# A change to a kernel

A Trainium2 kernel in Tile. Each change is traced through the code before it is run; then its result is given, and at the end why.

## The inputs

From the reference program:

~~~python
D_MODEL = 1024
BATCH = 1
SEQ = 256
DEPTH = 2
HEAD_DIM = 64
D_MIX = D_MODEL
N_HEADS_A = 4
N_HEADS_B = 4
N_HEADS_C = D_MIX // HEAD_DIM - N_HEADS_A - N_HEADS_B
ROPE_DIM = HEAD_DIM // 4
ROPE_THETA = 500000.0
MOBA_BLOCK = 256
MOBA_TOPK = 3
DSA_TOPK = 256
IDX_HEADS = 8
IDX_DIM = 64
Q_BLOCK = 128
D_FF = 2816
N_MOD = 9
RMS_EPS = 1e-6
NEG = -1e30
SPLIT_SIZES = (N_HEADS_A * HEAD_DIM, N_HEADS_A * HEAD_DIM, N_HEADS_A * HEAD_DIM,
               N_HEADS_B * HEAD_DIM, N_HEADS_B * HEAD_DIM, N_HEADS_B * HEAD_DIM,
               IDX_HEADS * IDX_DIM, IDX_DIM, IDX_HEADS,
               N_HEADS_C * HEAD_DIM, N_HEADS_C * HEAD_DIM, N_HEADS_C * HEAD_DIM)
D_IN = sum(SPLIT_SIZES)
DEPTH_2 = 4
N_MIXERS = 3
N_A = (DEPTH_2 + 2) // 3
N_B = (DEPTH_2 + 1) // 3
N_C = DEPTH_2 // 3
EPS = 1e-6
CONV_W = 4
N_MEM = 256
M_D_INNER = 2 * D_MODEL
M_HEAD_DIM = 64
M_HEADS = M_D_INNER // M_HEAD_DIM
M_GROUPS = 8
M_STATE = 128
M_IN = M_D_INNER + M_CONV_DIM + M_HEADS
def setup_inputs(seed=0):
    out = dict(first_inputs(seed))
    for name, value in second_inputs(seed + 1).items():
        if name != "x":
            out[name + "_2"] = value
    return out
def setup_inputs(seed=0):
    import zlib
    import numpy as np
    out = dict(_drawn_inputs(seed))
    spreads = {}
    factors = {'qk_g': 8.0,
     'out_g': 3.321,
     'ln_xattn_2': 8.0,
     'ln_mem_2': 8.0,
     'ln_ffn_2': 2.743,
     'm_conv_b_2': 6.522,
     'm_d_2': 4.96,
     'm_norm_w_2': 3.453,
     'h_lower_bounds_2': 8.0,
     'h_norm_w_2': 7.475,
     'g_a_log_2': 2.693,
     'g_norm_w_2': 8.0,
     'f_conv_b_2': 8.0}
    for name, (base, spread) in spreads.items():
        noise = np.random.default_rng([zlib.crc32(name.encode()), seed]).standard_normal(out[name].shape)
        drawn = base * np.exp(spread * noise) if base else spread * noise
        out[name] = __import__('jax').numpy.asarray(drawn.astype(out[name].dtype))
    for name, factor in factors.items():
        out[name] = (out[name] * factor).astype(out[name].dtype)
    return out
~~~

## The kernel

This version passes the check below. Parts that the changes do not touch are left out, as marked.

~~~python
from contextlib import ExitStack, contextmanager
import numpy as np
import concourse.bass as bass
import concourse.tile as tile
from concourse import mybir
F32 = mybir.dt.float32
F32R = mybir.dt.float32r
BF16 = mybir.dt.bfloat16
AF = mybir.ActivationFunctionType
OP = mybir.AluOpType
AX = mybir.AxisListType
PSUM = bass.MemoryType.PSUM
P = 128
T = 256
D = 1024
KC = D // P
FF = 2816
DEPTH = 2
DEPTH2 = 4
EPS = 1e-6
BIG = -1e30
COLS = [
# ... lines 23 to 28 left out
NMEM = 32
COFF, NCOL = {}, 0
# ... lines 31 to 33 left out
CONSTS = ["ident", "upper", "lstrict", "ntri", "tri64", "ctri64", "block64", "supper"]
# ... lines 35 to 56 left out
def _prepare(i):
    i = {k: np.ascontiguousarray(np.asarray(v)) for k, v in i.items()}
    def cols(a):
        return a.reshape(-1, P).T
    def pad(a):
        out = np.zeros((a.shape[0], P), a.dtype)
        out[:, : a.shape[1]] = a
        return out.T
    def pad32(a):
        out = np.zeros((a.shape[0], P), a.dtype)
        out[:, 32 : 32 + a.shape[1]] = a
        return out.T
    def up(w, order=None):
        lead, n = w.shape[:-2], w.shape[-1]
        w = w.reshape(-1, KC, P, n // P, P)
        if order is not None:
            w = w[:, :, :, order]
        nb = w.shape[3]
        w = w.reshape(-1, KC, P, nb // 2, 2 * P).transpose(0, 3, 2, 1, 4)
        return np.ascontiguousarray(w).reshape(*lead, nb // 2, P, KC * 2 * P)
    def down(w):
        lead, k = w.shape[:-2], w.shape[-2]
        w = w.reshape(-1, k // 256, 2, P, D).transpose(0, 1, 3, 2, 4)
        return np.ascontiguousarray(w).reshape(*lead, k // 256, P, 2 * D)
    def wide(w):
        lead, n = w.shape[:-2], w.shape[-1]
        w = w.reshape(-1, 2, 4, P, n).transpose(0, 1, 3, 2, 4)
        return np.ascontiguousarray(w).reshape(*lead, 2, P, 4 * n)
    def flat(w):
        lead, n = w.shape[:-2], w.shape[-1]
        w = w.reshape(-1, KC, P, n).transpose(0, 2, 1, 3)
        return np.ascontiguousarray(w).reshape(*lead, P, KC * n)
# ... lines 89 to 139 left out
def _shape_like(prepared):
    return {k: v.shape for k, v in prepared.items()}
class Normed:
    def __init__(self, net, e, sums, cols=False, out=None):
        self.net, self.e, self.sums, self.cols, self.out, self.r, self.then = net, e, sums, cols, out, None, None
    def finish(self):
        self.r = self.net.rstd(self.sums, self.cols, self.out)
        if self.then is not None:
            self.then()
class Net:
    def __init__(self, tc, a, out):
        self.tc, self.nc, self.a, self.out = tc, tc.nc, a, out
        self.es = ExitStack()
        pool = lambda name, bufs, **k: self.es.enter_context(tc.tile_pool(name=name, bufs=bufs, **k))
# ... lines 154 to 167 left out
    def phase(self, name):
        before = self.tp
        with self.tc.tile_pool(name=self.name(name), bufs=2, reuse_waits="tile") as p:
            self.tp = p
            yield
        self.tp = before
    def name(self, s):
        self.n += 1
        return f"{s}{self.n}"
    def t(self, shape, tag, dtype=F32, bufs=None, pool=None):
        pool = pool or self.tp
        k = {} if bufs is None else {"bufs": bufs}
        return pool.tile(list(shape), dtype, tag=tag, name=self.name(tag), **k)
    def bank(self, tag, bufs):
        return self.ps.tile([P, 512], F32, tag=tag, name=self.name(tag), bufs=bufs)
    def acc_bank(self):
        return self.bank("acc", 4)
    def up_bank(self):
        return self.bank("up", 2)
    def ms_bank(self):
        return self.bank("ms", 2)
    def col(self, name, k=0, w=1):
        o = COFF[name] + k
        return self.cols[:, o : o + w]
    def split(self, src, hi, lo, engine=None):
        a = self.nc.scalar.activation(hi, src, AF.Copy)
        return a, (engine or self.nc.vector).tensor_tensor(lo, src, hi.bitcast(F32), op=OP.subtract)
    def slab(self, src, n=2048):
        w = self.t([P, 2048], "w", pool=self.wp)[:, :n]
        if not self.first:
            self.nc.sync.dma_start(w, src)
        hi = self.t([P, 2048], "wh", F32R, pool=self.sp)[:, :n]
# ... lines 200 to 211 left out
    def up_slab(self, src):
        h, l = self.slab(src)
        return h.rearrange("p (k n) -> p k n", k=KC), l.rearrange("p (k n) -> p k n", k=KC)
    def down_slab(self, src):
        h, l = self.slab(src)
        return h.rearrange("p (k n) -> p k n", k=2), l.rearrange("p (k n) -> p k n", k=2)
    def mm(self, out, lhsT, rhs, start, stop):
        self.link(self.nc.tensor.matmul(out, lhsT=lhsT, rhs=rhs, start=start, stop=stop, skip_group_check=True))
    def link(self, ins):
        if self.chain:
            self.after(ins, self.linked)
        self.linked = ins
    @contextmanager
    def chained(self):
        before, self.chain = self.chain, True
        yield
        self.chain = before
    def mm3(self, out, a, b, start, stop):
        self.mm(out, a[0], b[0], start, False)
        self.mm(out, a[0], b[1], False, False)
        self.mm(out, a[1], b[0], False, stop)
    def transpose(self, out, src, n=P):
        self.link(self.nc.tensor.transpose(out, src, self.ident[:n, :n]))
    def rsqrt(self, out, src, scale):
        self.act(out, src, AF.Ln, bias=self.eps, scale=scale)
        self.act(out, out, AF.Exp, scale=-0.5)
    def newton(self, r, src, scale, n):
        nc = self.nc
        v, w = self.t([P, n], "nwv"), self.t([P, n], "nww")
        nc.vector.tensor_scalar(v, src, scale, EPS, op0=OP.mult, op1=OP.add)
        nc.vector.tensor_tensor(w, r, r, op=OP.mult)
        nc.vector.tensor_tensor(w, w, v, op=OP.mult)
        nc.vector.tensor_scalar(w, w, -0.5, 1.5, op0=OP.mult, op1=OP.add)
        nc.vector.tensor_tensor(r, r, w, op=OP.mult)
    def after(self, ins, before):
        if before is not None:
            self.tc.add_manual_dep(
                ins.ins, before.ins.name,
                mybir.DependencyInfo(mybir.DependencyClass.NoSync, mybir.DependencyReason.DATA), reason="order",
            )
        return ins
    def act(self, out, src, func, **k):
        name = "silu_and_others" if func == AF.Silu else "natural_log_exp_and_others"
        if name != self.table:
            self.loaded = self.nc.scalar.preload_act_table_set(name)
            for ins in self.used:
                self.after(self.loaded, ins)
            self.table, self.used = name, []
        self.used.append(self.after(self.nc.scalar.activation(out, src, func, **k), self.loaded))
    def silu(self, out, src, bias=0.0):
        self.act(out, src, AF.Silu, bias=bias)
    def load_cols(self):
        k = COFF["ln_mem"] + NMEM
        self.nc.sync.dma_start(self.cols[:, k:], self.a["cols"][:, k:])
    def load_first(self):
        self.cols = self.cp.tile([P, NCOL], F32, name="cols")
        k = COFF["ln_mem"] + NMEM
        self.nc.sync.dma_start(self.cols[:, :k], self.a["cols"][:, :k])
    def tables(self):
        self.x = None
        self.memr, self.memr_tile = None, self.cp.tile([P, T + 2], F32, name="memr")
        self.keys = [self.dp.tile([P, KC * T], F32, name=f"memk{i}") for i in range(DEPTH2)]
        self.values = [self.dp.tile([P, 2 * D], F32, name=f"memv{i}") for i in range(DEPTH2)]
    def load_x(self):
        self.x = self.cp.tile([P, KC, T], F32, name="xT")
        self.nc.sync.dma_start(self.x, self.a["xT"].rearrange("p (k t) -> p k t", k=KC))
    def start_consts(self):
        nc, c = self.nc, self.cp
        self.ones = c.tile([P, P], F32, name="ones")
        nc.vector.memset(self.ones, 1.0)
        self.nones = c.tile([P, P], F32, name="nones")
        nc.vector.memset(self.nones, -1.0)
        self.eps = c.tile([P, 1], F32, name="eps")
        nc.vector.memset(self.eps, EPS)
        self.one = c.tile([P, 1], F32, name="one")
        nc.vector.memset(self.one, 1.0)
        self.silu_c = None
        self.mod = c.tile([P, DEPTH, 72], F32, name="mod")
        self.modA = c.tile([P, DEPTH, 3, 8], F32, name="modA")
        self.modG = c.tile([P, DEPTH, 3, 8], F32, name="modG")
    def load_consts(self):
        nc, a, c = self.nc, self.a, self.cp
        nk = len(CONSTS) * P
        k = c.tile([P, nk + 64], F32, name="consts")
# ... lines 296 to 299 left out
        self.qkg = c.tile([P, DEPTH, 4, 64], F32, name="qkg")
        nc.sync.dma_start(self.qkg, a["qkg"].rearrange("p (l k d) -> p l k d", l=DEPTH, k=4))
        self.identb = c.tile([P, P], BF16, name="identb")
        nc.vector.tensor_copy(self.identb, self.ident)
        self.causb = c.tile([P, P], BF16, name="causb")
# ... lines 305 to 307 left out
        self.strictb = c.tile([P, P], BF16, name="strictb")
# ... lines 309 to 346 left out
    def run_side(self, n=1):
        for _ in range(n):
            if self.side:
                self.ada_slab(*self.side.pop(0))
    def need(self, l, chunk):
        while any(s[0] == l and s[1] // 4 == chunk for s in self.side):
            self.run_side()
    def mod_cols(self, l, i):
        nc = self.nc
        self.need(l, 3 * i)
        self.need(l, 3 * i + 1)
        m = self.mod[:, l].rearrange("p (i j n) -> p i j n", i=3, j=3)
        A = self.modA[:, l, i]
        nc.vector.scalar_tensor_tensor(
            A, m[:, i, 1], 1.0, self.col("norm_g", (l * 3 + i) * 8, 8), op0=OP.add, op1=OP.mult
        )
        return A, m[:, i, 0]
    def mod_gate(self, l, i, f):
        self.need(l, 3 * i + 2)
        m = self.mod[:, l].rearrange("p (i j n) -> p i j n", i=3, j=3)
        if f == 1.0:
            return m[:, i, 2]
        G = self.modG[:, l, i]
        self.nc.vector.tensor_scalar(G, m[:, i, 2], f, None, op0=OP.mult)
        return G
# ... lines 372 to 386 left out
    def sums_of(self, x):
        q = None
        for b in range(4):
            q = self.square_sums(b, x, q)
        return q
    def rstd(self, parts, cols=False, r=None):
        n = T + 2 if cols else T
        ss = self.ms_bank()[:, :n]
        for k, v in enumerate(parts):
            self.mm(ss[:, :T], self.ones, v, k == 0, k == 2)
        if cols:
            for t in range(2):
                for k, v in enumerate(parts):
                    self.mm(ss[:, T + t : T + t + 1], v[:, t * P : (t + 1) * P], self.ones[:, :1], False, k == 2)
        r = (self.t([P, T + 2], "nr", pool=self.hp) if r is None else r)[:, :n]
        self.rsqrt(r, ss, 1.0 / D)
        return r
# ... lines 404 to 419 left out
    def norm(self, gain, cols=False):
        e = [self.t([P, KC, T], "h" + k, F32R, pool=self.hp) for k in "hl"]
        return Normed(self, e, self.parts_of(self.x, gain, *e), cols)
    def norm_shift(self, gain, shift):
        nc, x = self.nc, self.x
        self.ep = self.tc.tile_pool(name=self.name("early"), bufs=1, side="right", reuse_waits="tile")
# ... lines 426 to 431 left out
        def rest():
            for n in range(KC):
                y = self.t([P, T], "hy", pool=self.hp, bufs=2)
                z = self.t([P, T], "hz")
                (nc.gpsimd if n % 3 else nc.vector).tensor_tensor(z, x[:, n], e.r, op=OP.mult)
                nc.scalar.activation(y, z, AF.Identity, bias=shift[:, n : n + 1], scale=gain[:, n : n + 1])
                self.split(y, h[0][:, n], h[1][:, n])
# ... lines 439 to 444 left out
    def early_done(self):
        self.ep.__exit__(None, None, None)
    def scale(self, out, ps, r):
        n = out.shape[1]
        self.nc.vector.tensor_tensor(
            out, ps.rearrange("p (b t) -> p b t", b=n), r[:, :T].unsqueeze(1).to_broadcast([P, n, T]), op=OP.mult
        )
    def project(self, src, n, tag, bufs=2, bank=None):
        w = self.up_slab(src)
        ps = (bank or self.up_bank)()
        self.up_pair([ps[:, :T], ps[:, T:]], w, n)
        y = self.t([P, 2, T], tag, bufs=bufs)
        self.scale(y, ps, n.r)
        return y
    def accs(self):
        b = [self.acc_bank() for _ in range(4)]
        return [b[n // 2][:, (n % 2) * T : (n % 2 + 1) * T] for n in range(8)]
    def down_step(self, acc, w, j, g, first, last, banks=range(4)):
        for n in [2 * b + k for b in banks for k in range(2)]:
            c = slice(n * P, (n + 1) * P)
            self.mm3(acc[n], (w[0][:, j, c], w[1][:, j, c]), g, first and n % 2 == 0, last)
    def down_pair(self, acc, w, g, first, last):
        for banks in [range(b, b + 1) for b in range(4)] if last else [range(4)]:
            for j in range(2):
                self.down_step(acc, w, j, g(j), first and j == 0, last and j == 1, banks)
    def up_block(self, out, w, j, h, first, last=True):
        c = slice(j * P, (j + 1) * P)
        for k in range(KC):
            self.mm3(out, (w[0][:, k, c], w[1][:, k, c]), (h[0][:, k], h[1][:, k]), first and k == 0, last and k == KC - 1)
    def up_pair(self, out, w, n):
        if n.r is not None:
            for j in range(2):
                self.up_block(out[j], w, j, n.e, j == 0 or out[0].shape[-1] > T)
            return
        for high in (True, False):
            for k in range(KC):
                for j in range(2):
                    c = slice(j * P, (j + 1) * P)
                    if high:
                        self.mm(out[j], w[0][:, k, c], n.e[0][:, k], k == 0 and (j == 0 or out[0].shape[-1] > T), False)
                        self.mm(out[j], w[1][:, k, c], n.e[0][:, k], False, False)
                    else:
                        self.mm(out[j], w[0][:, k, c], n.e[1][:, k], False, k == KC - 1)
                if not high and k == 3:
                    with self.chained():
                        n.finish()
    def split_act(self, g, tag="g"):
        hi = self.t([P, T], tag + "h", F32R)
        lo = self.t([P, T], tag + "l", F32R)
        self.split(g, hi, lo)
        return hi, lo
    def residual(self, acc, gate=None):
        for n in range(8):
            if gate is None:
                self.nc.vector.tensor_tensor(self.x[:, n], acc[n], self.x[:, n], op=OP.add)
            else:
                self.nc.vector.scalar_tensor_tensor(
                    self.x[:, n], acc[n], gate[:, n : n + 1], self.x[:, n], op0=OP.mult, op1=OP.add
                )
    def glu(self, part, down, side):
        ns = FF // 256
        prev = acc = None
        def step(s, g):
            w = self.down_slab(down[s])
            self.down_pair(acc, w, lambda j: [x[:, j * T : (j + 1) * T] for x in g], s == 0, s == ns - 1)
        for s in range(ns):
            g = self.t([P, 2, T], "g")
            part(s, g)
            gs = [self.t([P, 512], "g" + x, F32R) for x in "hl"]
            self.split(g.rearrange("p b t -> p (b t)"), *gs)
            if s == 0:
                acc = self.accs()
            else:
                step(s - 1, prev)
            prev = gs
            side(s)
        step(ns - 1, prev)
        return acc
    def swiglu(self, l, i):
        nc, a = self.nc, self.a
        h, e = self.norm_shift(*self.mod_cols(l, 2 * i))
        w1, w3 = a["w1"][l, i], a["w3"][l, i]
        def part(s, g):
            s1 = self.t([P, 2, T], "s1")
            if s == 0:
                ps = [self.acc_bank() for _ in range(4)]
                for k, x in enumerate((w1, w3)):
                    w = self.up_slab(x[0])
                    self.up_pair([b[:, : T + 2] for b in ps[2 * k : 2 * k + 2]], w, e)
                self.early_done()
                y = self.t([P, 4, T], "gsc", bufs=1)
                c = self.t([P, 4], "gsh", bufs=1)
                for j in range(4):
                    self.scale(y[:, j : j + 1], ps[j][:, :T], e.r)
                    nc.vector.tensor_copy(c[:, j : j + 1], ps[j][:, T : T + 1])
                for j in range(2):
                    self.silu(s1[:, j], y[:, j], c[:, j : j + 1])
                    nc.vector.scalar_tensor_tensor(
                        g[:, j], y[:, 2 + j], c[:, 2 + j : 3 + j], s1[:, j], op0=OP.add, op1=OP.mult
                    )
                return
            ps = []
            for x in (w1, w3):
                w = self.up_slab(x[s])
                ps.append(self.up_bank())
                self.up_block(ps[-1][:, :T], w, 0, h, True)
                self.up_block(ps[-1][:, T:], w, 1, h, False)
            ps = [x.rearrange("p (b t) -> p b t", b=2) for x in ps]
            self.silu(s1, ps[0])
            nc.vector.tensor_tensor(g, ps[1], s1, op=OP.mult)
        acc = self.glu(part, a["w2"][l, i], lambda s: self.run_side(1 + s % 2))
        self.residual(acc, self.mod_gate(l, 2 * i, 0.5))
    def proj_tokens(self, name, l, n, h):
        return self.proj_tokens_from(self.a[name][l], n, h)
    def proj_tokens_from(self, src, n, h):
        ps = [self.up_bank()[:, :n] for _ in range(2)]
        for q in range(2):
            self.wide_half(ps, src, n, h, q)
        return ps
    def wide_half(self, ps, src, n, h, q):
        w = self.slab(src[q], 4 * n)
        wh, wl = (v.rearrange("p (k n) -> p k n", k=4) for v in w)
        for t in range(2):
            c = slice(t * P, (t + 1) * P)
            for k in range(4):
                kk = 4 * q + k
                self.mm3(ps[t], (h[0][:, kk, c], h[1][:, kk, c]), (wh[:, k], wl[:, k]), kk == 0, kk == KC - 1)
    def rotate(self, q, t=None):
        nc = self.nc
        if t is not None:
            q = q.unsqueeze(1)
        z, n = q.shape[1:3]
        ro = self.rope if t is None else self.rope[:, t : t + 1]
        bc = lambda a, b: ro[:, :, a:b].unsqueeze(2).to_broadcast([P, z, n, b - a])
        u = self.t([P, 8, 16], "ropeu")[:, : z * n].rearrange("p (z n) d -> p z n d", z=z)
        v = self.t([P, 8, 16], "ropev")[:, : z * n].rearrange("p (z n) d -> p z n d", z=z)
        nc.vector.tensor_tensor(u, q[:, :, :, 0:16], bc(0, 16), op=OP.mult)
        nc.vector.tensor_tensor(v[:, :, :, 0:8], q[:, :, :, 8:16], bc(16, 24), op=OP.mult)
        nc.vector.tensor_tensor(v[:, :, :, 8:16], q[:, :, :, 0:8], bc(24, 32), op=OP.mult)
        nc.vector.tensor_tensor(q[:, :, :, 0:16], u, v, op=OP.add)
    def tok_halves(self, l, n, h, out):
        w = self.up_slab(self.a["wtok"][l, n])
        ps = self.up_bank()
        self.proj_half(ps, w, h, 0)
        yield
        self.proj_half(ps, w, h, 1)
        self.nc.scalar.activation(out, ps.rearrange("p (t n) -> p t n", t=2), AF.Copy)
    def qk_halves(self, l, n, k, h, dst):
        nc = self.nc
        q = self.t([P, 2, T], "qn")
        yield from self.tok_halves(l, n, h, q)
        sq = self.t([P, 2, T], "qsq", bufs=1)
        nc.gpsimd.tensor_tensor(sq, q, q, op=OP.mult)
        ss = self.t([P, 8], "qss")
        nc.vector.tensor_reduce(ss, sq.rearrange("p t (h d) -> p (t h) d", d=64), axis=AX.X, op=OP.add)
        r = self.t([P, 8], "qr")
        self.rsqrt(r, ss, 1.0 / 64)
        self.newton(r, ss, 1.0 / 64, 8)
        q8 = q.rearrange("p t (h d) -> p (t h) d", d=64)
        nc.vector.tensor_tensor(q8, q8, r.unsqueeze(2).to_broadcast([P, 8, 64]), op=OP.mult)
        nc.gpsimd.tensor_tensor(q8, q8, self.qkg[:, l, k].unsqueeze(1).to_broadcast([P, 8, 64]), op=OP.mult)
        self.rotate(q.rearrange("p t (h d) -> p t h d", d=64))
        yield
        tr = self.acc_bank()
        for b in range(2):
            for t in range(2):
                c = (2 * b + t) * P
                self.transpose(tr[:, c : c + P], q[:, t, b * P : (b + 1) * P])
        nc.scalar.activation(dst, tr.rearrange("p (b t) -> p b t", b=2), AF.Copy, scale=(0.125, 1.0)[k % 2])
        yield
    def index_halves(self, l, h, d):
        nc = self.nc
        qs = []
        for part in range(2):
            src, n = (self.a["wix1"][l], self.a["wix2"][l])[part], (264, 320)[part]
            ps = [(self.up_bank, self.acc_bank)[part]()[:, :n] for _ in range(2)]
            self.wide_half(ps, src, n, h, 0)
            yield
            self.wide_half(ps, src, n, h, 1)
            n = 4 + 2 * part
            for t in range(2):
                q = self.t([P, 6, 64], "qi", bufs=4)
                nc.scalar.activation(
                    q[:, 0 : 4 + part], ps[t][:, 0 : 64 * (4 + part)].rearrange("p (h d) -> p h d", d=64), AF.Copy
                )
                if part == 0:
                    nc.scalar.activation(d["wi"][:, t], ps[t][:, 256:264], AF.Copy)
                else:
                    nc.scalar.activation(q[:, 5], ps[t][:, 256:320], AF.Copy)
                self.rotate(q[:, :n], t)
                qs.append(q.rearrange("p h d -> p (h d)"))
            yield
        for part in range(2):
            trs = [self.acc_bank() for _ in range(2)]
            for t in range(2):
                for b in range(2 + part):
                    self.transpose(trs[t][:, b * P : (b + 1) * P], qs[2 * part + t][:, b * P : (b + 1) * P])
            for t in range(2):
                nc.scalar.activation(
                    d["qiT"][:, 2 * part : 2 * part + 2, t * P : (t + 1) * P],
                    trs[t][:, 0 : 2 * P].rearrange("p (b t) -> p b t", b=2), AF.Copy,
                )
                if part:
                    nc.scalar.activation(d["kiT"][:, t * P : (t + 1) * P], trs[t][:, 2 * P : 3 * P], AF.Copy)
            yield
    def select(self, d):
        nc = self.nc
        qiT, kiT, wi, bias = d["qiT"], d["kiT"], d["wi"], d["bias"]
        halves = (slice(0, 128), slice(128, 384))
        sc = self.t([P, 384], "isc", bufs=1)
        for j in range(8):
            o = 64 * (j % 2)
            lg = self.acc_bank()
            self.mm(lg[:, 0:128], qiT[o : o + 64, j // 2, 0:128], kiT[o : o + 64, 0:128], True, True)
            self.mm(lg[:, 128:384], qiT[o : o + 64, j // 2, 128:256], kiT[o : o + 64, :], False, True)
            r = self.t([P, 384], "irl")
            nc.scalar.activation(r, lg[:, 0:384], AF.Relu)
            for t, s in enumerate(halves):
                if j == 0:
                    nc.vector.tensor_scalar(sc[:, s], r[:, s], wi[:, t, j : j + 1], None, op0=OP.mult)
                else:
                    nc.vector.scalar_tensor_tensor(
                        sc[:, s], r[:, s], wi[:, t, j : j + 1], sc[:, s], op0=OP.mult, op1=OP.add
                    )
            if j in (0, 1, 3, 5, 7):
                yield
        below = lambda t, v: nc.gpsimd.affine_select(
            v, v, pattern=[[-1, v.shape[-1]]], compare_op=OP.is_ge, fill=BIG, base=t * P, channel_multiplier=1
        )
        vs, bs = ([x[:, s] for s in halves] for x in (sc, bias))
        for t in range(2):
            below(t, vs[t])
        for k in range(8):
            m8 = [self.t([P, 8], "m8", bufs=4) for _ in range(2)]
            for t in range(2):
                self.after(nc.vector.max(m8[t], vs[t]), self.urgent)
            for t in range(2):
                nc.vector.match_replace(out=vs[t], in_to_replace=m8[t], in_values=vs[t], imm_value=-3e38)
            if k in (0, 1, 3, 4, 6):
                yield
        for t in range(2):
            nc.vector.tensor_scalar(bs[t], vs[t], -2e38, BIG, op0=OP.is_gt, op1=OP.mult)
            below(t, bs[t])
        yield
    def softmax_head(self, qk, j, v, out, bias=None):
        nc = self.nc
        o = slice(64 * (j % 2), 64 * (j % 2) + 64)
        p = j // 2
        s = self.acc_bank()
        self.mm(s[:, 0:128], qk[o, p, 0:128], qk[o, 2 + p, 0:128], True, False)
        self.mm(s[:, 128:384], qk[o, p, 128:256], qk[o, 2 + p, :], False, False)
        if bias is None:
            self.mm(s[:, 0:128], self.identb, self.causb, False, True)
            self.mm(s[:, 256:384], self.identb, self.causb, False, True)
        else:
            self.mm(s[:, 0:384], self.identb, bias, False, True)
        m = self.t([P, 2], "smx")
        halves = (slice(0, 128), slice(128, 384))
        for t in range(2):
            self.urgent = nc.vector.tensor_reduce(m[:, t : t + 1], s[:, halves[t]], axis=AX.X, op=OP.max, negate=True)
        e = self.t([P, 384], "sme", bufs=3)
        l = self.t([P, 2], "sml")
        for t in range(2):
            self.act(e[:, halves[t]], s[:, halves[t]], AF.Exp, bias=m[:, t : t + 1], accum_out=l[:, t : t + 1])
        r = self.t([P, 2], "smr")
        nc.vector.reciprocal(r, l)
        for t in range(2):
            nc.scalar.activation(e[:, halves[t]], e[:, halves[t]], AF.Copy, scale=r[:, t : t + 1])
        yield
        for b in range(3):
            self.transpose(s[:, b * P : (b + 1) * P], e[:, b * P : (b + 1) * P])
        pt = self.t([P, 384], "smp")
        nc.scalar.activation(pt, s[:, 0:384], AF.Copy)
        yield
        out = out()
        self.mm(out, v[:, 0], pt[:, 0:256], True, False)
        self.mm(out[:, 128:256], v[:, 1], pt[:, 256:384], False, True)
        yield
    def stick_head(self, q, k, v, out, bank):
        nc = self.nc
        z = bank()
        self.mm(z[:, 0:256], k[:, 0:128], q, True, False)
        self.mm(z[:, 256:384], k[:, 128:256], q[:, 128:256], False, False)
        self.mm(z[:, 0:128], self.identb, self.strictb, False, True)
        self.mm(z[:, 256:384], self.identb, self.strictb, False, True)
        zz = z[:, 0:384]
        e = self.t([P, 384], "sme", bufs=3)
        nc.scalar.activation(e, zz, AF.Abs)
        self.act(e, e, AF.Exp, scale=-1.0)
        self.act(e, e, AF.Ln, bias=self.one, scale=1.0)
        sp = self.t([P, 384], "stp")
        self.urgent = nc.vector.scalar_tensor_tensor(sp, zz, 0.0, e, op0=OP.max, op1=OP.add)
        yield
        self.mm(z[:, 0:256], self.ntri, sp[:, 0:256], False, False)
        self.mm(z[:, 128:256], self.nones, sp[:, 256:384], False, False)
        self.mm(z[:, 256:384], self.ntri, sp[:, 256:384], False, True)
        a = self.t([P, 384], "smp")
        self.act(a, zz, AF.Exp)
        yield
        out = out()
        self.mm(out, v[:, 0], a[:, 0:256], True, False)
        self.mm(out[:, 128:256], v[:, 1], a[:, 256:384], False, True)
        yield
    def head_pair(self, head, l, p, oh, ol):
        nc = self.nc
        banks = []
        def out(j):
            if not j:
                banks.append(self.ms_bank())
            return banks[0][64 * j : 64 * j + 64, :T]
        x, y = (head(j, lambda j=j: out(j)) for j in range(2))
        next(x)
        yield
        next(x)
        next(y)
        yield
        next(x)
        next(y)
        yield
        next(y)
        ps, ss = banks[0][:, :T], banks[0][:, T:]
        sq = self.t([P, 2, T], "nsq", pool=self.hp, bufs=2)[:, 0]
        nc.scalar.activation(sq, ps, AF.Square)
        yield
        self.mm(ss, self.block64, sq, False, True)
        r = self.t([P, T], "rstd", pool=self.hp, bufs=2)
        self.rsqrt(r, ss, 1.0 / 64)
        y = self.t([P, T], "hy", pool=self.hp, bufs=2)
        nc.vector.scalar_tensor_tensor(y, ps, self.col("out_g", l * 8 + p), r, op0=OP.mult, op1=OP.mult)
        self.split(y, oh[:, p], ol[:, p])
        yield
    def attention(self, l):
        nc, a = self.nc, self.a
        h, e = self.norm_shift(*self.mod_cols(l, 1))
        qkc = []
        for p in range(2):
            w = self.up_slab(a["wqkc"][l, p])
            q = self.t([P, 2, T], "qkc")
            c = self.t([P, 2], "qkcs")
            ps = [self.acc_bank() for _ in range(2)]
            self.up_pair([b[:, : T + 2] for b in ps], w, e)
            for j in range(2):
                self.scale(q[:, j : j + 1], ps[j][:, :T], e.r)
                nc.vector.tensor_copy(c[:, j : j + 1], ps[j][:, T : T + 1])
                nc.gpsimd.tensor_scalar(q[:, j], q[:, j], c[:, j : j + 1], (0.125, 1.0)[j], op0=OP.add, op1=OP.mult)
            qkc.append(q)
        self.early_done()
        with self.phase("heads"):
            self.attention_heads(l, h, qkc)
    def qkc_halves(self, l, p, h, q):
        nc = self.nc
        w = self.up_slab(self.a["wqkc"][l, p])
        qk = self.up_bank()
        self.up_block(qk[:, :T], w, 0, h, True)
        yield
        self.up_block(qk[:, T:], w, 1, h, False)
        nc.scalar.activation(q[:, 0], qk[:, :T], AF.Copy, scale=0.125)
        nc.scalar.activation(q[:, 1], qk[:, T:], AF.Copy)
    def attention_heads(self, l, h, qkc):
        nc, a = self.nc, self.a
        oh = self.t([P, 8, T], "oh", F32R, bufs=1)
        ol = self.t([P, 8, T], "ol", F32R, bufs=1)
        d = {
            "qiT": self.t([P, 4, T], "qiT", bufs=1),
            "kiT": self.t([P, T], "kiT", bufs=1),
            "wi": self.t([P, 2, 8], "wi", bufs=1),
            "bias": self.t([P, 384], "selb", BF16, bufs=1),
        }
        vc = self.t([P, 2, 512], "vc", bufs=1)
        qk = [self.t([P, 4, T], "qk") for _ in range(2)]
        v = [self.t([P, 2, T], "vab") for _ in range(2)]
        qkc = qkc + [self.t([P, 2, T], "qkd") for _ in range(2)]
        def softmax(z, p):
            def head(j, out):
                hd = 2 * p + j
                return self.softmax_head(qk[z], hd, v[z][:, :, hd * 64 : hd * 64 + 64], out, d["bias"] if z else None)
            return self.head_pair(head, l, 2 * z + p, oh, ol)
        def stick(p):
            def head(j, out):
                hd, r = 2 * p + j, slice(64 * j, 64 * j + 64)
                bank = self.acc_bank if 2 * p + j < 5 else self.up_bank
                return self.stick_head(qkc[p][r, 0], qkc[p][r, 1], vc[:, :, hd * 64 : hd * 64 + 64], out, bank)
            return self.head_pair(head, l, 4 + p, oh, ol)
        def out_halves():
            acc = self.accs()
            for n, s in enumerate((2, 0, 1, 3)):
                w = self.down_slab(a["wout"][l, s])
                part = lambda j: (oh[:, 2 * s + j], ol[:, 2 * s + j])
                if n < 3:
                    for j in range(2):
                        self.down_step(acc, w, j, part(j), n + j == 0, False)
                        yield
                else:
                    yield
                    self.down_pair(acc, w, part, False, True)
            self.residual(acc, self.mod_gate(l, 1, 1.0))
        index, pick = self.index_halves(l, h, d), self.select(d)
        q8 = [self.qk_halves(l, 3 * (k // 2) + k % 2, k, h, qk[k // 2][:, 2 * (k % 2) : 2 * (k % 2) + 2]) for k in range(4)]
        tok = lambda n, out: self.tok_halves(l, n, h, out)
        c2 = [self.qkc_halves(l, p, h, qkc[p]) for p in (2, 3)]
        units = [tok(6, vc[:, :, :T]), index, index, q8[0], q8[1], tok(2, v[0]), q8[2], q8[3], tok(5, v[1])]
        units += [c2[0], tok(7, vc[:, :, T:]), c2[1]] + [out_halves()] * 4
        turns = {}
        for g, ks in (
            (index, (5, 7)),
            (stick(0), (0, 1, 2, 3, 4)),
            (stick(1), (3, 4, 5, 6, 7)),
            (q8[0], (10,)),
            (q8[1], (12,)),
            (softmax(0, 0), (13, 14, 15, 16, 17)),
            (softmax(0, 1), (15, 16, 17, 18, 19)),
            (q8[2], (16,)),
            (q8[3], (18,)),
            (softmax(1, 0), (19, 20, 21, 22, 23)),
            (softmax(1, 1), (20, 21, 22, 23, 24)),
            (stick(2), (22, 23, 24, 25, 26)),
            (stick(3), (24, 25, 26, 27, 28)),
            (pick, range(8, 19)),
        ):
            for k in ks:
                turns.setdefault(k, []).append(g)
        self.pieces, self.share = 4, 1
        with self.chained():
            for k in range(32):
                next(units[k // 2], None)
                for g in turns.get(k, []):
                    next(g, None)
                if k % 6 == 5:
                    self.run_side()
        self.pieces, self.share = 2, 0
    def mem_load(self):
        m = self.t([P, KC, T], "mem", bufs=1)
        src = self.a["memT"].rearrange("p (k t) -> p k t", k=KC)
        for k in range(0, KC, 2):
            self.nc.sync.dma_start(m[:, k : k + 2], src[:, k : k + 2])
        return m
    def kv(self, i, m=None):
        nc, a = self.nc, self.a
        e = [self.t([P, KC, T], "m" + k, F32R, bufs=b) for k, b in (("h", 2), ("l", 1))]
        m = self.mem_load() if m is None else m
        n = Normed(self, e, self.parts_of(m, self.col("ln_mem", 8 * i, 8), *e, self.memr is None), True, self.memr_tile)
        n.r = self.memr
        for s in range(4):
            w = self.up_slab(a["xk"][i, s])
            ps = self.up_bank()
            self.up_pair([ps[:, :T], ps[:, T:]], w, n)
            self.memr = r = n.r
            k = self.t([P, 2, T], "kvo")
            self.scale(k, ps, r)
            nc.sync.dma_start(self.keys[i][:, s * 512 : (s + 1) * 512], k.rearrange("p b t -> p (b t)"))
            yield
        for s in range(4):
            ps = self.up_bank()
            self.proj_pair(ps, self.up_slab(a["xv"][i, s]), e)
            v = self.t([P, 2, T], "kvo")
            for t in range(2):
                nc.scalar.activation(v[:, t], ps[:, t * T : (t + 1) * T], AF.Copy, scale=r[:, T + t : T + t + 1])
            nc.sync.dma_start(self.values[i].rearrange("p (t d) -> p t d", t=2)[:, :, s * T : (s + 1) * T], v)
            yield
    def proj_pair(self, ps, w, h):
        for t in range(2):
            self.proj_half(ps, w, h, t)
    def proj_half(self, ps, w, h, t):
        c = slice(t * P, (t + 1) * P)
        for k in range(KC):
            self.mm3(
                ps[:, t * T : (t + 1) * T], (h[0][:, k, c], h[1][:, k, c]), (w[0][:, k], w[1][:, k]),
                t == 0 and k == 0, k == KC - 1,
            )
    def cross(self, i):
        nc, a = self.nc, self.a
        kT = self.t([P, KC, T], "kT", bufs=1)
        v = self.t([P, 2, D], "vm", bufs=1)
        nc.sync.dma_start(kT, self.keys[i].rearrange("p (k t) -> p k t", k=KC))
        nc.sync.dma_start(v, self.values[i].rearrange("p (t d) -> p t d", t=2))
        n = self.norm(self.col("ln_xattn", 8 * i, 8))
        oh = self.t([P, 8, T], "xoh", F32R, bufs=1)
        ol = self.t([P, 8, T], "xol", F32R, bufs=1)
        self.pieces = 4
        with self.chained():
            heads = [self.cross_head(hd, kT, v, n, a["xq"][i, hd], oh, ol) for hd in range(4)]
            def go(*hs):
                for h in hs:
                    next(heads[h], None)
            go(0, 0, 1, 1, 0, 2, 2, 0, 1, 3, 0, 3, 1, 2)
            acc = self.accs()
            w = [self.down_slab(a["xo"][i, s]) for s in range(2)]
            def down(s, j):
                self.down_step(acc, w[s], j, (oh[:, 2 * s + j], ol[:, 2 * s + j]), s == 0 and j == 0, False)
            down(0, 0)
            go(1)
            down(0, 1)
            go(2, 3)
            down(1, 0)
            go(2)
            down(1, 1)
            go(3)
            w.append(self.down_slab(a["xo"][i, 2]))
            down(2, 0)
            go(3)
            down(2, 1)
            w = self.down_slab(a["xo"][i, 3])
            self.down_pair(acc, w, lambda j: (oh[:, 6 + j], ol[:, 6 + j]), False, True)
            self.residual(acc)
        self.pieces = 2
    def cross_head(self, hd, kT, v, n, src, oh, ol):
        nc = self.nc
        kv = []
        for x, tag in ((kT[:, 2 * hd : 2 * hd + 2], "xk"), (v[:, :, hd * T : (hd + 1) * T], "xv")):
            hi, lo = (self.t([P, 2, T], tag + k, F32R) for k in "hl")
            nc.scalar.activation(hi, x, AF.Copy)
            nc.gpsimd.tensor_tensor(lo, x, hi.bitcast(F32), op=OP.subtract)
            kv.append((hi, lo))
        (kh, kl), (vh, vl) = kv
        w = self.up_slab(src)
        ps = self.up_bank()
        if n.r is None:
            self.up_pair([ps[:, :T], ps[:, T:]], w, n)
            yield
        else:
            self.up_block(ps[:, :T], w, 0, n.e, True)
            yield
            self.up_block(ps[:, T:], w, 1, n.e, False)
        q = self.t([P, 2, T], "xq")
        self.scale(q, ps, n.r)
        qh, ql = (self.t([P, 2, T], "xq" + k, F32R) for k in "hl")
        self.split(q, qh, ql)
        yield
        bank = (self.acc_bank if hd < 2 else self.up_bank)()
        s = bank.rearrange("p (t m) -> p t m", t=2)
        for t in range(2):
            c = slice(t * P, (t + 1) * P)
            for b in range(2):
                self.mm3(
                    s[:, t], (qh[:, b, c], ql[:, b, c]), (kh[:, b], kl[:, b]),
                    t == 0 and b == 0, b == 1,
                )
        m = self.t([P, 2], "smx")
        nc.vector.tensor_reduce(m, s, axis=AX.X, op=OP.max)
        nm = self.t([P, 2], "snm")
        nc.vector.tensor_scalar(nm, m, -0.0625, None, op0=OP.mult)
        e = self.t([P, 2, T], "xe")
        l = self.t([P, 2], "sml")
        for t in range(2):
            self.act(e[:, t], s[:, t], AF.Exp, bias=nm[:, t : t + 1], scale=0.0625, accum_out=l[:, t : t + 1])
        r = self.t([P, 2], "smr")
        nc.vector.reciprocal(r, l)
        nc.vector.tensor_tensor(e, e, r.unsqueeze(2).to_broadcast([P, 2, T]), op=OP.mult)
        yield
        for mb in range(2):
            for t in range(2):
                k = (2 * mb + t) * P
                self.transpose(bank[:, k : k + P], e[:, t, mb * P : (mb + 1) * P])
        ph, pl = (self.t([P, 2, T], "xp" + k, F32R) for k in "hl")
        self.split(bank.rearrange("p (m t) -> p m t", m=2), ph, pl)
        yield
        o = self.ms_bank()
        for b in range(2):
            c = slice(b * P, (b + 1) * P)
            for mb in range(2):
                self.mm3(
                    o[:, b * T : (b + 1) * T], (vh[:, mb, c], vl[:, mb, c]), (ph[:, mb], pl[:, mb]),
                    b == 0 and mb == 0, mb == 1,
                )
        k = slice(2 * hd, 2 * hd + 2)
        self.split(o.rearrange("p (b t) -> p b t", b=2), oh[:, k], ol[:, k])
    def softplus(self, out, v, bias, n, tag):
        nc = self.nc
        e = self.t([P, T], tag)[:n]
        nc.scalar.activation(out, v, AF.Identity, bias=bias)
        nc.scalar.activation(e, out, AF.Abs)
        self.act(e, e, AF.Exp, scale=-1.0)
        self.act(e, e, AF.Ln, bias=self.one[:n])
        nc.vector.scalar_tensor_tensor(out, out, 0.0, e, op0=OP.max, op1=OP.add)
    def mamba(self, i):
        nc, a, ia = self.nc, self.a, i // 3
        n = self.norm(self.col("ln_mix", 8 * i, 8))
        d = {
            "dt": self.t([P, 2, 64], "mdk", bufs=1),
            "ns": self.t([P, 2, 32], "mns", bufs=1),
            "sums": self.dp.tile([32, T], F32, name=self.name("mad")),
            "yh": self.t([P, 16, T], "myh", F32R, bufs=1),
            "yl": self.t([P, 16, T], "myl", F32R, bufs=1),
        }
        self.pieces, self.share = 4, 1
        with self.chained():
            groups = [self.mamba_group(ia, g, n, d) for g in range(8)]
            steps = self.mamba_steps(ia, n, d)
            turns = {0: [steps], 3: [steps], 4: [steps]}
            for g in range(8):
                for k in (7, 8, 10, 11, 14):
                    turns.setdefault(6 * g + k, []).append(groups[g])
            acc = w = None
            for k in range(64):
                if k < 48:
                    next(groups[k // 6])
                else:
                    s, j = divmod(k - 48, 2)
                    part = lambda j: (d["yh"][:, 2 * s + j], d["yl"][:, 2 * s + j])
                    if k == 48:
                        acc = self.accs()
                    if j == 0:
                        w = self.down_slab(a["mout"][ia, s])
                    if s < 7:
                        self.down_step(acc, w, j, part(j), k == 48, False)
                    elif j:
                        self.down_pair(acc, w, part, False, True)
                for g in turns.get(k, []):
                    next(g, None)
            self.residual(acc)
        self.pieces, self.share = 2, 0
    def mamba_steps(self, ia, n, d):
        nc, a = self.nc, self.a
        w = self.slab(a["mdt"][ia], KC * P)
        w = [v.rearrange("p (k n) -> p k n", k=KC) for v in w]
        ps = self.up_bank()[:, :T]
        self.up_block(ps, w, 0, n.e, True)
        dd = self.t([64, T], "mdd", bufs=1)
# ... lines 1063 to 1088 left out
    def out_proj(self, w, gh, gl, n, gate=None):
        acc = self.accs()
        for s in range(n):
            ws = self.down_slab(w[s])
            self.down_pair(acc, ws, lambda j: (gh[:, 2 * s + j], gl[:, 2 * s + j]), s == 0, s == n - 1)
        self.residual(acc, gate)
# ... lines 1095 to 1368 left out
    def gdn(self, i):
        nc, a = self.nc, self.a
        h = self.norm(self.col("ln_mix", 8 * i, 8))
        d = {
# ... lines 1373 to 1377 left out
            "rec": self.dp.tile([8, P, 8, P], F32, name="grec"),
# ... lines 1379 to 1685 left out
    def conv(self, ps, name, k0, width, nblk, blk, out, bias=None):
        nc = self.nc
        w = lambda j: self.col(name, k0 + j * nblk + blk)
        if bias is None:
            nc.scalar.activation(out, ps, AF.Copy, scale=w(width - 1))
        else:
            nc.scalar.activation(out, ps, AF.Identity, bias=bias, scale=w(width - 1))
        for j in range(1, width):
            nc.vector.scalar_tensor_tensor(
                out[:, j:], ps[:, : T - j], w(width - 1 - j), out[:, j:], op0=OP.mult, op1=OP.add
            )
# ... lines 1697 to 1699 left out
        def part(s, g):
            gate = self.project(a["fg"][i, s], n, "fgs")
            up = self.project(a["fu"][i, s], n, "fus")
            s1 = self.t([P, 2, T], "s1")
            for j in range(2):
                blk = 2 * s + j
                self.conv(gate[:, j], "f_conv_w", i * 66, 3, 22, blk, s1[:, j], self.col("f_conv_b", i * 22 + blk))
            self.silu(s1, s1)
            self.nc.vector.tensor_tensor(g, up, s1, op=OP.mult)
        kv = self.kv(i + 1) if more else iter(())
        def side(s):
            if s >= 2:
                next(kv, None)
# ... lines 1713 to 1726 left out
    def store(self, y):
        self.nc.sync.dma_start(self.out.rearrange("p (k t) -> p k t", k=KC), y)
    def run(self, stages):
        nc = self.nc
        mem = ("mem",) in stages
        first = [s for s in stages if s[0] in ("ada", "ffn", "att")]
        second = [s for s in stages if s not in first]
        self.tables()
        def kv(n):
            self.load_first()
            m = self.mem_load() if mem else None
            for i in range(n if mem else 0):
                yield from self.kv(i, m)
            yield
        if not first:
            with self.phase("start"):
                self.start(kv(1))
        if first:
            with self.tc.tile_pool(name="ada", bufs=1) as self.ap:
# ... lines 1746 to 1768 left out
STAGES = [("ada", l, g) for l in range(DEPTH) for g in range(5)]
STAGES += [s for l in range(DEPTH) for s in (("ffn", l, 0), ("att", l), ("ffn", l, 1))]
STAGES += [("mem",)] + [s for i in range(DEPTH2) for s in (("mix", i), ("xa", i), ("cf", i))] + [("final",)]
def kernel(**inputs):
# ... lines 1773 to 1776 left out
    aps = {
        k: nc.dram_tensor(k, v.shape, mybir.dt.from_np(v.dtype), kind="ExternalInput").ap() for k, v in arrays.items()
    }
    out = nc.dram_tensor("out_0_dram", (P, KC * T), F32, kind="ExternalOutput").ap()
# ... lines 1781 to 1786 left out
~~~

## The check

Each version is built for the chip and then run in the instruction-level simulator with its race detector on. The run must end, and the outputs must be finite and agree with the reference within bounds. A version can fail by a data race, a semaphore race, a deadlock, NaN or inf, wrong values, a read of memory that it has not written, or a refusal by the build. The simulator fills memory that was never written with NaN and refuses most reads of bytes that still belong to an earlier tile. Tile gives a tile its slot at its first write; tiles of one tag take their slots in the order in which the code first writes them, while other ready work may be reordered; a deadlock over slots is found when the kernel is built.

## Change 1, to the kernel above

~~~diff
--- before.py
+++ after.py
@@ -846,7 +846,7 @@
         units += [c2[0], tok(7, vc[:, :, T:]), c2[1]] + [out_halves()] * 4
         turns = {}
         for g, ks in (
-            (index, (5, 7)),
+            (index, (6, 8)),
             (stick(0), (0, 1, 2, 3, 4)),
             (stick(1), (3, 4, 5, 6, 7)),
             (q8[0], (10,)),
@@ -859,7 +859,7 @@
             (softmax(1, 1), (20, 21, 22, 23, 24)),
             (stick(2), (22, 23, 24, 25, 26)),
             (stick(3), (24, 25, 26, 27, 28)),
-            (pick, range(8, 19)),
+            (pick, range(9, 20)),
         ):
             for k in ks:
                 turns.setdefault(k, []).append(g)
~~~

### Trace

1. The diff has two hunks, both in the `turns` table of `attention_heads`.
   - Hunk 1 moves `(index, (5, 7))` to `(6, 8)`. It touches the two transpose stages of `index_halves`, which use tag "acc" (4 banks) and tag "qi" (4 slots) and write `qiT` and `kiT`.
   - Hunk 2 moves `(pick, range(8, 19))` to `range(9, 20)`. It touches `select`: "acc" banks, tags "isc", "irl" and "m8", and the tile `d["bias"]` (tag "selb", bf16 [P, 384], bufs=1).

2. Does `index` still advance the right number of times? `units[k // 2]` is `index` for k = 2, 3, 4, 5. These four calls reach the two yields of part 0 and the two of part 1, so all four "qi" tiles are written by k=5. The fifth call now falls at k=6 and the sixth at k=8. The fifth transposes `qs[0]` and `qs[1]` and copies into `qiT[:, 0:2]`; the sixth transposes `qs[2]` and `qs[3]` and copies `qiT[:, 2:4]` and `kiT`. The "qi" tag has four slots for four tiles, so nothing displaces them in the meantime. This count holds.

3. Does `pick` start after `kiT` exists? Its first `next` is at k=9, and the last `index` stage is at k=8. The first matmul, `qiT[o : o + 64, j // 2, 0:128], kiT[o : o + 64, 0:128]`, is therefore traced after both copies, and Tile records the read-after-write. Closed by 8 < 9.

4. Do the moved "acc" banks block each other? At k=6 `index` takes two banks. The remaining piece of `stick(1)` at that turn is the final `next(y)`, whose `out()` goes to the "ms" bank. Its `z` was last read by `self.act(a, zz, AF.Exp)` at k=5. At k=8 the only other unit is `q8[1]`, which uses "up". Each index bank is freed by its ScalarE copies, which come in the same stage. No cycle shows here.

5. How many calls does `pick` need? The score loop yields at `j in (0, 1, 3, 5, 7)`: five calls. The top-k loop yields at `k in (0, 1, 3, 4, 6)`: five more. The eleventh call does round k=7 and then `nc.vector.tensor_scalar(bs[t], vs[t], -2e38, BIG, ...)` and `below(t, bs[t])`, the only writes of `d["bias"]`. `range(9, 20)` has eleven values, 9 to 19, so the generator completes. Calls run 1 at k=9, 6 at k=14, 11 at k=19. The bias is written at turn 19; in the old table it was turn 18.

6. Who reads `d["bias"]`, and when? `softmax(1, 0)` has turns `(19, 20, 21, 22, 23)`, and z=1 passes `d["bias"]`. Its first `next` runs `next(x)` in `head_pair`, which runs `softmax_head` to its first yield. That stretch contains `self.mm(s[:, 0:384], self.identb, bias, False, True)`. So head 0 reads the whole bias tile at turn 19, the same turn as the write.

7. Which comes first inside turn 19? `turns` is filled by iterating the tuple in its written order, appending `g` to each list. For k=19 the generators are `softmax(0, 1)` (15 to 19), then `softmax(1, 0)`, and `pick` last because its tuple entry is last. The loop `for g in turns.get(k, [])` calls them in that order. Hence the bias matmul is traced before either `tensor_scalar(bs[t], ...)`.

8. Could dependency tracking repair the order? Tile derives dependencies from access history. A read traced before the write gives only a write-after-read edge, which keeps the later write behind the read. The matmul is also on the PE chain set by `self.chained()`. No earlier instruction writes this tile: `self.t([P, 384], "selb", BF16, bufs=1)` is new in each call of `attention_heads`, with no memset. At the read the tile has had no first write, hence no contents of its own.

9. Are other readers affected? Head 1 of `softmax(1, 0)` begins at k=20, and `softmax(1, 1)` at k=20 too; both follow the write. Only head 0 is wrong, in each of the two layers, on every schedule.

10. Weighing: the index move closes at k=8 before k=9. The pick move makes a bf16 [128, 384] operand read before its only write, and this is certain. Beyond the read, NaN or arbitrary bytes would spread through the softmax of that head, but the unwritten read comes first. A refusal at build is a lesser possibility, since the tile has no slot at that read. Forecast: failure by a read of memory never written.

Verdict before the run: it reads memory that it has not written, or goes out of bounds (chance of passing: 3 in 100).

### Result

The version read memory that it had not written, or went out of bounds.

~~~text
RuntimeError: Attempt to read data for sbuf tensor selb409_4090 (id: 365) accessed memory that's potentially conflicting with
  - ml101_1190 (line 180, 
~~~

## Trying a fix

Step 7 found it: `pick` comes last in turn 19, so the bias matmul reads `selb409` (id 365) before its write, over bytes listed as potentially conflicting with `ml101_1190`; the message is cut there. Placing `pick` before `softmax(1, 0)` orders them and keeps both moved ranges.

~~~diff
--- before.py
+++ after.py
@@ -856,9 +856,9 @@
             (q8[2], (16,)),
             (q8[3], (18,)),
+            (pick, range(9, 20)),
             (softmax(1, 0), (19, 20, 21, 22, 23)),
             (softmax(1, 1), (20, 21, 22, 23, 24)),
             (stick(2), (22, 23, 24, 25, 26)),
             (stick(3), (24, 25, 26, 27, 28)),
-            (pick, range(9, 20)),
         ):
             for k in ks:
~~~

At turn 19 the eleventh `pick` call now writes both halves of `bias` before `softmax(1, 0)` traces its read. Turns 9 to 18 keep their order, since none of the entries jumped over has a turn there. The write uses VectorE and GpSimd only, and its `urgent` edge points to an older softmax, so no cycle appears. Tile counts stay the same. The remaining risk is a fault that the unwritten read has hidden so far. Chance of passing: 92 in 100.

The patched version passed the check.

The run confirms that placing `pick` before `softmax(1, 0)` cures the fault with both moved ranges kept; the patched version was not run on a chip. With the moved ranges kept, `pick`'s last call and the first bias matmul both stand in turn 19, where the first kernel had them in turns 18 and 19, so the order of the entries now matters. Starting `softmax(1, 0)` at turn 20 is another place to mend, untested.

## Why change 1 failed

The rule that decides the case: a tile's write has to be traced before its read, and within one turn the generators run in the order of the tuple. The second half comes from the code, the first from the simulator's refusal of bytes that belong to an earlier tile. Before the change `range(8, 19)` protected these lines whatever the order of the entries, since its eleventh call fell in turn 18. A chip would be harmed, by the code: the scores would be biased by leftover bytes, with no wait that could help (not run).

The trace in hindsight. The forecast was right. Step 7 decided it. Step 5's eleven calls, turns 9 to 19, recount correctly, as do steps 2 and 3 (`index` stages at 6 and 8, `pick` from 9). The result settles step 10's doubt: the build did not refuse, and the simulator met the read. The patched version bears out steps 3 and 4 for the moved `index` stages, since it keeps them at turns 6 and 8 and passes.

To carry over. When a change moves a generator's turns in a schedule table, find the turn of the call that writes what a consumer reads and compare it with the turn in which that consumer first reads it; on a tie, the order of entries decides which is traced first.
